# A change to a kernel

A Trainium2 kernel in Tile for eight cores. Each change is traced through the code before it is run; then its result is given, and at the end why.

## The inputs

From the reference program:

~~~python
D_MODEL = 1024
BATCH = 1
SEQ = 256
DEPTH = 2
GRID_W = 64
CTX_LEN = 256
RMS_EPS = 1e-6
N_MOD = 9
D_FF = 2816
POOL_WINDOWS = (2, 4, 8, 16)
POOL_GROUPS = len(POOL_WINDOWS)
POOL_DIM = D_MODEL // 2
POOL_GROUP_DIM = POOL_DIM // POOL_GROUPS
MLA_HEADS = D_MODEL // 128
QK_NOPE_DIM = 64
QK_ROPE_DIM = 32
QK_HEAD_DIM = QK_NOPE_DIM + QK_ROPE_DIM
V_HEAD_DIM = 64
Q_LORA_RANK = 768
KV_LORA_RANK = 256
ROPE_AXIS_DIM = QK_ROPE_DIM // 2
ROPE_THETA = 10000.0
ATTN_SCALE = 1.0 / math.sqrt(QK_HEAD_DIM)
QBLOCK = 128
AB_IN_DIM = POOL_DIM + Q_LORA_RANK + KV_LORA_RANK + QK_ROPE_DIM
AB_OUT_DIM = POOL_DIM + MLA_HEADS * V_HEAD_DIM
CONV_DIM = D_MODEL
CONV_WIDTH = 3
N_EVEN = (DEPTH + 1) // 2
N_ODD = DEPTH // 2
kernel_name = 'hybrid_pool_mla_shortconv_dit_block'
_drawn_inputs = setup_float32
def setup_float32(seed: int = 0) -> dict:
    key = jax.random.key(0)
    ks = jax.random.split(key, 24)
    def nrm(k, shape, scale):
        return jax.random.normal(k, shape, jnp.float32) * scale
    D, F = D_MODEL, D_FF
    return {
        'x': nrm(ks[0], (BATCH, SEQ, D), 1.0),
        'c': nrm(ks[1], (BATCH, D), 1.0),
        'ctx': nrm(ks[2], (BATCH, CTX_LEN, D), 1.0),
        'c_ctx': nrm(ks[3], (D,), 1.0),
        'norm_g': 1.0 + nrm(ks[4], (DEPTH, 3, D), 0.02),
        'w_mod': nrm(ks[5], (DEPTH, D, N_MOD * D), 0.5 * D ** -0.5),
        'b_mod': nrm(ks[6], (DEPTH, N_MOD * D), 0.02),
        'ffn_w_gate': nrm(ks[7], (DEPTH, 2, D, F), D ** -0.5),
        'ffn_w_up': nrm(ks[8], (DEPTH, 2, D, F), D ** -0.5),
        'ffn_w_down': nrm(ks[9], (DEPTH, 2, F, D), F ** -0.5),
        'ab_w_in': nrm(ks[10], (N_EVEN, D, AB_IN_DIM), D ** -0.5),
        'pool_w': nrm(ks[11], (N_EVEN, POOL_GROUPS, POOL_GROUP_DIM, POOL_GROUP_DIM), POOL_GROUP_DIM ** -0.5),
        'pool_scale': 1.0 + nrm(ks[12], (N_EVEN, POOL_DIM), 0.1),
        'q_norm_g': 1.0 + nrm(ks[13], (N_EVEN, Q_LORA_RANK), 0.02),
        'w_uq': nrm(ks[14], (N_EVEN, Q_LORA_RANK, MLA_HEADS * QK_HEAD_DIM), Q_LORA_RANK ** -0.5),
        'kv_norm_g': 1.0 + nrm(ks[15], (N_EVEN, KV_LORA_RANK), 0.02),
        'w_ukv': nrm(ks[16], (N_EVEN, KV_LORA_RANK, MLA_HEADS * (QK_NOPE_DIM + V_HEAD_DIM)), KV_LORA_RANK ** -0.5),
        'ab_w_out': nrm(ks[17], (N_EVEN, AB_OUT_DIM, D), AB_OUT_DIM ** -0.5),
        'conv_w_in': nrm(ks[18], (N_ODD, D, 3 * CONV_DIM), D ** -0.5),
        'conv_w': nrm(ks[19], (N_ODD, CONV_WIDTH, CONV_DIM), CONV_WIDTH ** -0.5),
        'conv_w_out': nrm(ks[20], (N_ODD, CONV_DIM, D), CONV_DIM ** -0.5),
        'final_norm_g': 1.0 + nrm(ks[21], (D,), 0.02),
    }
def setup_float32(seed=0):
    import zlib
    import numpy as np
    out = dict(_drawn_inputs(seed))
    spreads = {}
    factors = {'ctx': 4.654,
     'norm_g': 3.898,
     'q_norm_g': 8.0,
     'w_uq': 2.669,
     'kv_norm_g': 8.0,
     'final_norm_g': 2.765}
    for name, (base, spread) in spreads.items():
        noise = np.random.default_rng([zlib.crc32(name.encode()), seed]).standard_normal(out[name].shape)
        drawn = base * np.exp(spread * noise) if base else spread * noise
        out[name] = __import__('jax').numpy.asarray(drawn.astype(out[name].dtype))
    for name, factor in factors.items():
        out[name] = (out[name] * factor).astype(out[name].dtype)
    return out
def setup_inputs():
    return {k: jnp.asarray(v).astype(jnp.bfloat16) for k, v in setup_float32(0).items()}
~~~

## The kernel

This version passes the check below. Parts that the changes do not touch are left out, as marked.

~~~python
import math
import numpy as np
import ml_dtypes
from concourse import mybir
import concourse.bass as bass
BF = mybir.dt.bfloat16
FH = mybir.dt.float16
F32 = mybir.dt.float32
I32 = mybir.dt.int32
AF = mybir.ActivationFunctionType
ALU = mybir.AluOpType
AX = mybir.AxisListType
GROUPS = [list(range(8))]
ALL = ("core_a", "core_b", "hbm")
EPS = 1e-6
SCALE = 1.0 / math.sqrt(96.0)
FB = 2
W1, W2, WM = 16, 8, 12
T = 16
def input_shard_spec():
    return {
        "x": (None, ALL, None),
# ... lines 23 to 36 left out
def _perm():
    return np.array([32 * R + 16 * h + t for h in range(2) for R in range(8) for t in range(T)])
def _rope():
    tok = np.arange(256)
    f = np.power(np.float32(10000.0), -np.arange(0, 16, 2, dtype=np.float32) / np.float32(16))
    ar = (tok // 64)[:, None].astype(np.float32) * f
    ac = (tok % 64)[:, None].astype(np.float32) * f
    cos = np.concatenate([np.cos(ar), np.cos(ar), np.cos(ac), np.cos(ac)], 1)
    sin = np.concatenate([np.sin(ar), np.sin(ar), np.sin(ac), np.sin(ac)], 1)
    return cos.astype(np.float32), sin.astype(np.float32)
# ... lines 47 to 59 left out
def kernel(tc, ins, outs):
    E = mybir.EngineType
    with tc.manual_schedule(engines={E.PE, E.DVE, E.Activation, E.Pool, E.SP}):
        _body(tc, ins, outs)
def _body(tc, ins, outs):
    nc = tc.nc
    out = outs[0]
    P = 128
# ... lines 68 to 71 left out
    two = np.tile(np.eye(32), (2, 2))
    sel_d = nc.inline_tensor(np.concatenate([np.tile(np.eye(T), (8, 1)), np.concatenate([two, 0 * two], 0)], 1).astype(bf), name="c_sel")
# ... lines 74 to 78 left out
    with tc.sbuf_pool(name="sb", bufs=1) as sb, tc.psum_pool(name="ps", bufs=1) as pp:
        V, A, TE, G = nc.vector, nc.scalar, nc.tensor, nc.gpsimd
        def tile(shape, dt, name):
            return sb.tile(list(shape), dt, name=name)
        def rot(shape, dt, name, bufs=2):
            return sb.tile(list(shape), dt, name=name, tag=name, bufs=bufs)
        def ptile(shape, dt, tag):
            return pp.tile(list(shape), dt, name="ps_" + tag, tag=tag, bufs=2 if tag in "gu" else 1)
        def after(dma, ins_):
            tc.add_manual_dep(dma.ins, ins_.ins.name, mybir.DependencyInfo(mybir.DependencyClass.Sync, mybir.DependencyReason.DATA), reason="pace")
        shared = []
        def rtile(shape, dt, name):
            t = tile(shape, dt, name)
            shared.append(t)
            return t
        NMOD = (32, 64, 24, 24, 24, 24)
        r_mod = [rtile([P, 8, n], F32, f"r_mod{i}") for i, n in enumerate(NMOD)]
        NU, NR = 14, 14
# ... lines 97 to 122 left out
        def load_mod(w, l, k, c0, c1, step=1024):
            for c in range(c0, c1, step):
                nc.sync.dma_start(out=w[:, c:c + step], in_=ins["w_mod"][l, :, k * 3072 + c:k * 3072 + c + step])
# ... lines 126 to 136 left out
        def load_ffn(l, i, dd=512, pairs=""):
            wg = rot([P, 8, 352], BF, "wg", FB)
            wu = rot([P, 8, 352], BF, "wu", FB)
            wd = rot([P, 3, 1024], BF, "wd", FB)
            def gen():
                for w, src in ((wg, "ffn_w_gate"), (wu, "ffn_w_up")):
                    name = "gu"[w is wu]
                    cuts = [(q, 2) for q in range(0, 8, 2)] if name in pairs else [(q, 1) for q in range(8)]
                    if name == "u" and pairs == "U":
                        cuts = ((0, 2), (2, 2), (4, 1), (5, 1), (6, 1), (7, 1))
                    for q, kk in cuts:
                        yield nc.sync.dma_start(out=w[:, q:q + kk, :],
                                                in_=ins[src][l, i, q * P:(q + kk) * P, :].rearrange("(k p) f -> p k f", p=P))
                for c in range(0, 1024, dd):
                    for j in range(3):
                        m = P if j < 2 else 96
                        yield nc.sync.dma_start(out=wd[0:m, j, c:c + dd], in_=ins["ffn_w_down"][l, i, j * P:j * P + m, c:c + dd])
            return (wg, wu, wd), gen()
# ... lines 155 to 197 left out
        with tc.collective(replica_groups=GROUPS, shared_outs=[t[:] for t in shared], sems=nsem) as cc:
            sems = iter(cc.sems)
            def gather(dst, src, pattern, **sizes):
                s = next(sems)
                inc = cc.remote_dma_broadcast_einops(dst, src, remote_sem=s, repeat=pattern, sizes=sizes)
                cc.wait_inc(s, inc, acquire=[dst])
            def scatter(dst, src, pattern, **sizes):
                s = next(sems)
                inc = cc.remote_dma_broadcast_einops(dst, src, remote_sem=s, rearrange=pattern, sizes=sizes)
                cc.wait_inc(s, inc, acquire=[dst])
            iu, ip = iter(r_u), iter(r_p)
            FC = ((0, 128), (1, 128), (2, 96))
            t3 = lambda ap: ap.rearrange("p (r t) -> p r t", t=T)
            def bc8(ap, n=T):
                return ap.unsqueeze(2).to_broadcast([P, 8, n])
# ... lines 213 to 216 left out
            msend = [tile([P, n], F32, f"modsend{i}") for i, n in enumerate(NMOD)]
            def mod_mm(idx, w, at, cols, j0, j1, tag="u", defer=False):
                n = (j1 - j0) * cols
                pm = ptile([P, 2 * n], F32, tag)
                for j in range(j0, j1):
                    o = 2 * cols * (j - j0)
                    TE.matmul(pm[:, o:o + 2 * cols], w[:, j * P:(j + 1) * P], scv[:, 0:2 * cols], start=True, stop=True)
                f = lambda: V.tensor_reduce(out=msend[idx][:, at // 2:at // 2 + n], in_=pm[:].rearrange("p (n w) -> p n w", w=2), axis=AX.X, op=ALU.add)
                return f if defer else f()
            def mod_send(idx):
                gather(r_mod[idx][:], msend[idx][:], "R p f -> S p R f")
            def mod_sum(idx):
                md = tile([P, NMOD[idx]], F32, f"modsum{idx}")
                V.tensor_reduce(out=md[:], in_=r_mod[idx][:].rearrange("p r f -> p f r"), axis=AX.X, op=ALU.add)
                return md
            bT, last = {}, {}
            SH, GS, GT = {}, {}, {}
            def ss_coef(key, l, k, m):
                mb = tile([P, 16], F32, "mb" + "%d%d%s" % key)
                V.tensor_tensor(out=mb[:], in0=m, in1=bT[l][:, k * 24:k * 24 + 16], op=ALU.add)
                gs = tile([P, 8], F32, "gs" + "%d%d%s" % key)
                V.scalar_tensor_tensor(out=gs[:], in0=mb[:, 8:16], scalar=1.0, in1=ng(l, k), op0=ALU.add, op1=ALU.mult)
                GS[key], SH[key] = gs[:], mb[:, 0:8]
            def gate_coef(key, l, k, m, mul):
                g2 = tile([P, 8], F32, "gt" + "%d%d%s" % key)
                V.tensor_tensor(out=g2[:], in0=m, in1=bT[l][:, k * 24 + 16:k * 24 + 24], op=ALU.add)
                if mul != 1.0:
                    V.tensor_scalar(out=g2[:], in0=g2[:], scalar1=mul, scalar2=None, op0=ALU.mult)
                GT[key] = g2[:]
# ... lines 246 to 260 left out
            def square(h):
                sq = rot([P, 8, T], BF, "sq", 4)
                V.tensor_tensor(out=sq[:], in0=h[:], in1=h[:], op=ALU.mult)
                return sq
            def mean_sq(sq):
                pms = ptile([P, T], F32, "st")
                TE.matmul(pms[:], epsl[:, 0:P], epsl[:, P:P + T], start=True, stop=False)
                for c in range(8):
                    TE.matmul(pms[:], ones[:], sq[:, c, :], start=False, stop=(c == 7))
                return pms
            def mean_sq2(sq):
                pms = ptile([P, 2 * T], F32, "st")
                TE.matmul(pms[:], epsl[:, 0:P], epsl[:, P:P + 2 * T], start=True, stop=False)
                for c in range(8):
                    TE.matmul(pms[:], ones[:], sq[:, c, :, :].rearrange("p a t -> p (a t)"), start=False, stop=(c == 7))
                return pms[:, 0:T], pms[:, T:2 * T]
            def stats(h):
                return mean_sq(square(h))
            def rs_b(rs):
                return rs[:].unsqueeze(1).to_broadcast([P, 8, T])
            def scaled(h, key):
                hg = rot([P, 8, T], F32, "hn", 4)
                V.tensor_tensor(out=hg[:], in0=h[:], in1=bc8(GS[key]), op=ALU.mult)
                return hg
            def norm_tail(*jobs, mid=None):
                normed(*((hg[:], hg, pms) for hg, pms, key in jobs), mid=mid)
                us = rot([P, len(jobs), 8, T], FH, "us%d" % len(jobs), 4 if len(jobs) == 1 else 1)
                for i, (hg, pms, key) in enumerate(jobs):
                    V.tensor_tensor(out=us[:, i], in0=hg[:], in1=bc8(SH[key]), op=ALU.add)
                last["own"] = us
                out = [send_u(us[:, i]) for i in range(len(jobs))]
                return out if len(jobs) > 1 else out[0]
            def norm_own(hg, pms, key, out):
                normed((hg[:], hg, pms))
                V.tensor_tensor(out=out, in0=hg[:], in1=bc8(SH[key]), op=ALU.add)
# ... lines 296 to 310 left out
            def send_u(us):
                d = next(iu)
                gather(d[:].rearrange("p r c t -> p r (c t)"), us.rearrange("p c t -> p (c t)"), "R p f -> S p R f")
                return d
            def sum_up(d):
                y = ptile([P, 8, T], F32, "y")
                for c in range(8):
                    TE.matmul(y[:, c, :], d[c // 4][:, (c % 4) * P:(c % 4 + 1) * P], sel[:, 0:T], start=True, stop=True)
                return y
            def update(h, d, gkey, y=None):
                y = sum_up(d) if y is None else y
                tmp = rot([P, 8, T], F32, "tmp")
                i = V.tensor_tensor(out=tmp[:], in0=y[:], in1=bc8(GT[gkey]), op=ALU.mult)
                V.tensor_tensor(out=h[:], in0=h[:], in1=tmp[:], op=ALU.add)
                return i
            def down(pairs, n, tag="o"):
                po = ptile([P, 512], F32, "o%d" % n if tag == "o" else tag)
                for i, (a, b) in enumerate(pairs):
                    TE.matmul(po[:], a, b[:, n * 512:(n + 1) * 512], start=(i == 0), stop=(i == len(pairs) - 1))
                return po
            def push(po, n, d, eng):
                pt = rot([P, 512], FH, "part%d" % n)
                i = (A.copy if eng is A else V.tensor_copy)(out=pt[:], in_=po[:])
                scatter(d[n][:], pt[:], "R (S t) f -> S (R t) f", t=T)
                last["push"] = i
            class Half:
                def __init__(self, u, w, tag="y"):
                    self.tag = tag
                    self.u, (self.wg, self.wu, self.wd) = u, w
                    self.sg = rot([P, 3, P], F32, "sg")
                    self.hh = rot([P, 3, P], FH, "hh")
                def mm(self, ps, w, ch, m):
                    for k in range(8):
                        TE.matmul(t3(ps), w[:, k, ch * P:ch * P + m], self.u[:, :, k, :], start=(k == 0), stop=(k == 7))
                def g(self, a=0, b=3):
                    if a == 0:
                        self.pg = ptile([P, 3, P], F32, "g")
                    for ch, m in FC[a:b]:
                        self.mm(self.pg[0:m, ch, :], self.wg, ch, m)
                    if b == 3:
                        A.activation(out=self.sg[:, 0:2, :], in_=self.pg[:, 0:2, :], func=AF.Silu)
                        A.activation(out=self.sg[0:96, 2, :], in_=self.pg[0:96, 2, :], func=AF.Silu)
                def up(self):
                    self.up_mm(0)
                    self.up_mm(1)
                    self.up_hh()
                    self.up_mm(2)
                def up_mm(self, ch):
                    if ch == 0:
                        self.pu = ptile([P, 2, P], F32, "u")
                    if ch < 2:
                        self.mm(self.pu[:, ch, :], self.wu, ch, P)
                        return
                    pv = ptile([96, P], F32, self.tag)
                    self.mm(pv[:], self.wu, 2, 96)
                    V.scalar_tensor_tensor(out=self.hh[0:96, 2, :], in0=pv[:], scalar=1.0 / 16, in1=self.sg[0:96, 2, :],
                                           op0=ALU.mult, op1=ALU.mult)
                def up_hh(self):
                    V.scalar_tensor_tensor(out=self.hh[:, 0:2, :], in0=self.pu[:], scalar=1.0 / 16, in1=self.sg[:, 0:2, :],
                                           op0=ALU.mult, op1=ALU.mult)
                def down(self, d):
                    for n in range(2):
                        push(down([(self.hh[0:m, ch, :], self.wd[0:m, ch, :]) for ch, m in FC], n), n, d, A)
                def down_both(self, d):
                    po = [ptile([P, 512], F32, "o%d" % n) for n in range(2)]
                    for n, ch in ((0, 0), (0, 1), (1, 0), (0, 2), (1, 1), (1, 2)):
                        m = FC[ch][1]
                        TE.matmul(po[n][:], self.hh[0:m, ch, :], self.wd[0:m, ch, n * 512:(n + 1) * 512], start=(ch == 0), stop=(ch == 2))
                        if ch == 2:
                            push(po[n], n, d, A)
            def warm(n, tag="g", w=P):
                d = ptile([P, 512], F32, tag)
                for _ in range(n):
                    TE.matmul(d[:, 0:w], ones[:], warmer[:, 0:w], start=True, stop=True)
            identh = tile([P, P], FH, "identh")
            px = ptile([P, 8, 64], BF, "g")
# ... lines 387 to 402 left out
            def mod0(j0, j1):
                for j in range(j0, j1):
                    TE.matmul(pm[:].rearrange("p a b c -> p (a b c)")[:, 4 * j:4 * j + 4], wm0[0][:, j * P:(j + 1) * P], scv[:, 0:4], start=True, stop=True)
            mod0(0, 8)
            st4 = ptile([P, 64], F32, "st")
            TE.matmul(st4[:], epsl[:, 0:P], epsl[:, P:P + 64], start=True, stop=False)
            for c in range(8):
                TE.matmul(st4[:], ones[:], sq4[:, c, :], start=False, stop=(c == 7))
# ... lines 411 to 427 left out
            def sum0(s, si):
                V.tensor_reduce(out=m0[s][:], in_=r_mod[0][:].rearrange("p r (f a) -> p a f r", a=2)[:, si], axis=AX.X, op=ALU.add)
# ... lines 430 to 445 left out
            V.tensor_copy(out=identh[:], in_=ident[:])
            warm(10, w=512)
            H = {n: Half(u0[n], w_a0, "o1") for n, s in order}
            rp = {n: next(ip) for n, s in order}
# ... lines 450 to 454 left out
            H["hB"].up()
            mod_mm(1, wm0[0], 0, 2, 16, 24, "y")
            H["hB"].down(rp["hB"])
            mod_mm(1, wm0[1], 32, 2, 0, 24, "st")
            mod_send(1)
            H["gA"].g()
# ... lines 461 to 470 left out
            def coefs1(s, si):
                gate_coef((0, 0, s), 0, 0, m1v[:, 0:8, si], 8.0)
                ss_coef((0, 1, s), 0, 1, m1v[:, 8:24, si])
# ... lines 474 to 516 left out
            class KV:
                def __init__(self, i):
                    self.i, self.n = i, 2 * T
                    self.pz = ptile([P, 4, 2 * T], F32, "g")
                def z(self, u):
                    a, b = ((0, 64), (32, 96))[self.i]
                    rows = (slice(0, 64), slice(64, 128))[self.i]
                    for c in range(2):
                        for k in range(8):
                            TE.matmul(t3(self.pz[:, c, :]), w_kv[:, k, c * P:(c + 1) * P], u[:, :, k, :], start=(k == 0), stop=(k == 7))
                    for k in range(8):
                        TE.matmul(t3(self.pz[rows, 2, :]), wkr[:, k, a:b], u[:, :, k, :], start=(k == 0), stop=(k == 7))
                def zev(self):
                    n = self.n
                    self.sq = tile([P, 2, n], BF, f"kvsq{self.i}")
                    A.activation(out=self.sq[:], in_=self.pz[:, 0:2, :], func=AF.Square)
                    self.hz = tile([P, 2, n], F32, f"kvhz{self.i}")
                    self.last = A.copy(out=self.hz[:], in_=self.pz[:, 0:2, :])
                    if self.i == 0:
                        self.kt = tile([64, n], FH, "kvkt")
                        V.tensor_tensor(out=self.kt[:], in0=self.pz[0:64, 2, :], in1=ktab[:], op=ALU.mult)
                    else:
                        A.copy(out=snd[self.i][64:128, 2, :], in_=self.pz[64:128, 2, :])
                def ss(self, tag):
                    n = self.n
                    self.ps = ptile([P, n], F32, tag)
                    TE.matmul(self.ps[:], epsl[:, 0:P], epsl[:, P:P + n], start=True, stop=False)
                    for c in range(2):
                        TE.matmul(self.ps[:], ones4[:], self.sq[:, c, :], start=False, stop=(c == 1))
                    if self.i == 0:
                        TE.matmul(self.pz[64:128, 3, :], sel[0:64, 16:80], self.kt[:], start=True, stop=True)
                        A.copy(out=snd[0][64:128, 2, :], in_=self.pz[64:128, 3, :])
                def norm(self, fill=()):
# ... lines 550 to 564 left out
                def keys(self, tag):
                    r, n, o = r_kv[self.i], self.n, 256 * self.i
                    pk = ptile([P, 8, n], F32, tag)
                    for c in range(3):
                        TE.matmul(pk[:], wk3[:, c, :], r[:, :, c, :], start=(c == 0), stop=(c == 2))
                    A.copy(out=kx[:, o:o + 8 * n], in_=pk[:].rearrange("p r t -> p (r t)"))
                def gap(self):
                    n = self.n
                    self.zv = tile([P, 2, 8, n], FH, f"kvzv{self.i}")
                    G.tensor_copy(out=self.zv[:], in_=r_kv[self.i][:, :, 0:2, :].rearrange("p r c t -> p c r t"))
                def vals(self, tag, copy):
                    n, o = self.n, 256 * self.i
                    nb, z = 8 * n // P, self.zv[:].rearrange("p c r t -> p c (r t)")
                    pv = ptile([P, nb, 64], F32, tag)
                    for b in range(nb):
                        for c in range(2):
                            TE.matmul(pv[:, b, :], z[:, c, b * P:(b + 1) * P], wv[:, c, :], start=(c == 0), stop=(c == 1))
                    copy(out=vt[:, o // P:o // P + nb, :], in_=pv[:])
            zp = tile([P, 2, P], FH, "zp")
            zw = tile([P, 2, 64], FH, "zw")
            def zq(h):
                pz = ptile([96, P], F32, "o%d" % h)
                for k in range(8):
                    TE.matmul(t3(pz[:]), w_q[:, k, :], uh[h][:, :, k, :], start=(k == 0), stop=(k == 7))
                zs = rot([96, P], FH, "zqs")
                A.copy(out=zs[:], in_=pz[:])
                gather(r_zq[h][:], zs[:], "R p f -> S p R f")
                sq = rot([96, P], BF, "sqq")
                A.activation(out=sq[:], in_=pz[:], func=AF.Square)
                return sq
            sss = tile([P, 2], F32, "sss")
            def ssq(*sq):
                ps = ptile([P, 2], F32, "st")
                for h in range(2):
                    TE.matmul(ps[:, h:h + 1], sq[h][:], ones4[0:96, 0:1], start=True, stop=True)
                return ps
            def ssq_send(ps):
                i = V.tensor_copy(out=sss[:], in_=ps[:])
                gather(r_ss[:], sss[:], "R p f -> S p R f")
                return i
            def pool_z(h):
                pz = ptile([P, P], F32, "u")
                for k in range(8):
                    TE.matmul(t3(pz[:]), w_pl[:, k, :], uh[h][:, :, k, :], start=(k == 0), stop=(k == 7))
                A.copy(out=zp[:, h, :], in_=pz[:])
            def pool_w():
                pw = ptile([P, 2, 64], F32, "y")
                for h in range(2):
                    TE.matmul(pw[:, h, :], zp[:, h, :], wpool[:], start=True, stop=True)
                A.copy(out=zw[:], in_=pw[:])
            wm1 = [None] * 3
            wci = tile([P, 8, 3, P], BF, "wci")
            wco = tile([P, 1024], BF, "wco")
            def load_l1(k, n=384):
                wm1[k] = rot([P, 3072], BF, "wm", 3)
                for c in range(0, 3072, n):
                    yield nc.sync.dma_start(out=wm1[k][:, c:c + n], in_=ins["w_mod"][1, :, k * 3072 + c:k * 3072 + c + n])
            def load_more():
                for c in range(1152, 3072, 384):
                    yield nc.sync.dma_start(out=wm0[2][:, c:c + 384], in_=ins["w_mod"][0, :, 2 * 3072 + c:2 * 3072 + c + 384])
                yield nc.sync.dma_start(out=wpool[:], in_=ins["pool_w"][0, 0])
                yield nc.sync.dma_start(out=band[:], in_=band_d[bass.ds(pid, 1), :, :, :].rearrange("o p h f -> (o p) h f"))
                yield nc.sync.dma_start(out=wo[0:64, :], in_=ins["ab_w_out"][0, bass.ds(pid * 64 + 512, 64), :])
                yield nc.sync.dma_start(out=wo[64:128, :], in_=ins["ab_w_out"][0, bass.ds(pid * 64, 64), :])
            def load_conv():
                n = 2
                for j in (1, 2, 0):
                    for k in range(0, 8, n):
                        yield nc.sync.dma_start(out=wci[:, k:k + n, j, :], in_=ins["conv_w_in"][0, k * P:(k + n) * P, bass.ds(pid * 128 + j * 1024, 128)]
                                                .rearrange("(k p) f -> p k f", p=P))
            def load_wco():
                for c in (0, 512):
                    yield nc.sync.dma_start(out=wco[:, c:c + 512], in_=ins["conv_w_out"][0, :, c:c + 512])
            def run(gen, n=99, gate=None):
                for i in range(n):
                    dma = next(gen, None)
                    if dma is None:
                        return
                    if gate is not None and i == 0:
                        after(dma, gate)
            sqA = zq(0)
            sqB = zq(1)
            ug = tile([P, 2, 8, T], FH, "ug")
            norm_own(hg, st, (0, 1, "g"), ug[:, 0])
            gate_coef((0, 1, "h"), 0, 1, m1v[:, 24:32, 0], 1.0)
            pool_z(0)
            for k in range(2):
                A.activation(out=wk3[:, k, 0:64], in_=wukv[:, k, 0:64], func=AF.Copy, scale=kvg[:, k:k + 1])
                A.activation(out=wv[:, k, :], in_=wukv[:, k, 64:128], func=AF.Copy, scale=kvg[:, k:k + 1])
            yg = sum_up(rp["gB"])
            ps_ss = ssq(sqA, sqB)
            update(hT["gB"], rp["gB"], (0, 0, "g"), yg)
            run(load_more(), gate=ssq_send(ps_ss))
            w_b0, g_b0 = load_ffn(0, 1, pairs="u")
            run(g_b0)
            run(load_l1(0))
            sq, hg = square(hT["gB"]), scaled(hT["gB"], (0, 1, "g"))
            ycat = tile([P, 256], FH, "ycat")
            qx = tile([P, 256], FH, "qx")
            def q_of(h):
                pq = ptile([P, P], F32, "u")
                for c in range(8):
                    TE.matmul(pq[:], wq[:, c, :], r_zq[h][:, c, :], start=(c == 0), stop=(c == 7))
                return lambda: V.tensor_tensor(out=qx[:, h * P:(h + 1) * P], in0=pq[:], in1=qtab[:, h * P:(h + 1) * P], op=ALU.mult)
            KH = KV(0)
            KH.z(uo)
            KH.zev()
            stB = mean_sq(sq)
            q0 = q_of(0)
            KH.ss("y")
            q1 = q_of(1)
            norm_own(hg, stB, (0, 1, "g"), ug[:, 1])
            warm(5, "o0")
            KG = KV(1)
            KG.z(ug)
            KG.zev()
            KH.norm()
            def rs_q():
                x, y, r, q, z, m = (tile([P, 2], F32, "rq_" + n) for n in "xyrqzm")
                return [z[:, 0:1], z[:, 1:2], m[:, 0:1], m[:, 1:2]], (
                    lambda: V.tensor_reduce(out=x[:], in_=r_ss[:].rearrange("p r h -> p h r"), axis=AX.X, op=ALU.add),
                    lambda: V.tensor_scalar(out=x[:], in0=x[:], scalar1=1.0 / 3.0 / SCALE / SCALE, scalar2=EPS / SCALE / SCALE, op0=ALU.mult, op1=ALU.add),
                    lambda: V.tensor_scalar(out=y[:].bitcast(I32), in0=x[:].bitcast(I32), scalar1=-0.5, scalar2=1594953728.0, op0=ALU.mult, op1=ALU.add),
                    lambda: V.tensor_tensor(out=r[:], in0=x[:], in1=y[:], op=ALU.mult),
                    lambda: V.tensor_tensor(out=r[:], in0=r[:], in1=y[:], op=ALU.mult),
                    lambda: V.scalar_tensor_tensor(out=q[:], in0=r[:], scalar=-2.2533052, in1=r[:], op0=ALU.add, op1=ALU.mult),
                    lambda: V.scalar_tensor_tensor(out=z[:], in0=q[:], scalar=2.2825189, in1=y[:], op0=ALU.add, op1=ALU.mult),
                    lambda: V.tensor_scalar(out=m[:], in0=z[:], scalar1=-1.0, scalar2=None, op0=ALU.mult))
            s_ps, pr, ri, prT, mx = {}, {}, {}, {}, {}
            def scores(h, i):
                if i == 0:
                    s_ps[h] = ptile([P, 512], F32, "g")
                TE.matmul(s_ps[h][:, i * 256:(i + 1) * 256], qx[:, h * P:(h + 1) * P], kx[:, i * 256:(i + 1) * 256], start=True, stop=True)
            def smax(h, i):
                mx[h, i] = tile([P, 1], F32, f"mx{h}{i}")
                V.reduce_max(out=mx[h, i][:], in_=s_ps[h][:, i * 256:(i + 1) * 256], axis=AX.X)
            def soft(h):
                nmx = tile([P, 1], F32, f"nmx{h}")
                V.scalar_tensor_tensor(out=nmx[:], in0=mx[h, 0][:], scalar=mx[h, 1][:], in1=rsq[2 + h], op0=ALU.max, op1=ALU.mult)
                pr[h] = tile([P, 512], FH, f"pr{h}")
                sm = tile([P, 1], F32, f"sm{h}")
                A.activation(out=pr[h][:], in_=s_ps[h][:], func=AF.Exp, bias=nmx[:], scale=rsq[h], accum_out=sm[:])
                ri[h] = (sm, tile([P, 1], F32, f"ri{h}"))
            def prob(h):
                pT = ptile([P, 4, P], FH, "u")
                for j in range(4):
                    TE.transpose(pT[:, j, :], pr[h][:, j * P:(j + 1) * P], identh[:])
                return pT
            rb = {}
            def recip(h):
                V.reciprocal(out=ri[h][1][:], in_=ri[h][0][:])
            dgs = [tile([P, P], FH, f"dg{h}") for h in range(2)]
            def diag(h):
                V.tensor_scalar(out=dgs[h][:], in0=identh[:], scalar1=ri[h][1][:], scalar2=1.0 / (1.0 / 1024.0), op0=ALU.mult, op1=ALU.mult)
            def bcast(h):
                pb = ptile([64, P], F32, "g")
                TE.matmul(pb[:], ones[:, 0:64], dgs[h][:], start=True, stop=True)
                rb[h] = rot([P, 8, T], F32, "tmp")[0:64].rearrange("p c t -> p (c t)")
                A.copy(out=rb[h], in_=pb[:])
            def prob_ev(h, pT, copy):
                prT[h] = tile([P, 4, P], FH, f"prT{h}")
                copy(out=prT[h][:], in_=pT[:])
            def pv(h):
                o_ps = ptile([64, P], F32, ("y", "st")[h])
                for j in range(4):
                    TE.matmul(o_ps[:], vt[:, j, :], prT[h][:, j, :], start=(j == 0), stop=(j == 3))
                return lambda: V.tensor_tensor(out=ycat[0:64, h * P:(h + 1) * P], in0=o_ps[:], in1=rb[h], op=ALU.mult)
            def proj(h, eng):
                for n in range(2):
                    push(down([(ycat[:, h * P:(h + 1) * P], wo[:])], n, "og"[h]), n, d[h], eng[n])
            warm(3, "o0")
            KG.ss("st")
            pool_z(1)
            rsq, steps = rs_q()
            q0()
            KG.norm(steps)
            for f in steps[-2:]:
                f()
            q1()
            KH.keys("o1")
            warm(8, "o0")
            pool_w()
            mod_mm(2, wm0[2], 0, 1, 0, 24, "st")
            mod_send(2)
            scores(0, 0)
            scores(1, 0)
            smax(0, 0)
            smax(1, 0)
            KH.gap()
            py = ptile([64, 256], F32, "o0")
            for h in range(2):
                TE.matmul(py[:], zw[:, h, :], band[:, h, :], start=(h == 0), stop=(h == 1))
            V.tensor_scalar(out=ycat[64:128, :], in0=py[:], scalar1=tabB[0:64, 85:86], scalar2=None, op0=ALU.mult)
            KG.keys("y")
            scores(0, 1)
            KG.gap()
            smax(0, 1)
            scores(1, 1)
            KH.vals("o1", A.copy)
            soft(0)
            warm(16, "o0")
            smax(1, 1)
            soft(1)
            KG.vals("y", V.tensor_copy)
            warm(4, "o0")
            pT0 = prob(0)
            recip(0)
            prob_ev(0, pT0, V.tensor_copy)
            diag(0)
            pT1 = prob(1)
            bcast(0)
            y0 = pv(0)
            recip(1)
            prob_ev(1, pT1, V.tensor_copy)
            diag(1)
            y0()
            bcast(1)
            y1 = pv(1)
            y1()
            d = [next(ip), next(ip)]
            proj(0, (A, V))
            proj(1, (A, V))
            md2 = mod_sum(2)
            ss_coef((0, 2, "h"), 0, 2, md2[:, 0:16])
            gate_coef((0, 2, "h"), 0, 2, md2[:, 16:24], 8.0)
            warm(14, "o0")
            A.activation(out=junk[:, 1:2], in_=junk[:, 0:1], func=AF.Silu)
            HN = ("hA", "hB")
            class Late:
                def __init__(self, d, gkey, key, n="hB"):
                    self.d, self.gkey, self.key, self.n = d, gkey, key, n
                def a(self):
                    update(hT[self.n], self.d, self.gkey)
                    self.sq, self.hg = square(hT[self.n]), scaled(hT[self.n], self.key)
                def b(self):
                    self.st = mean_sq(self.sq)
                def c(self, mid=None):
                    return norm_tail((self.hg, self.st, self.key), mid=mid)
            i = update(hT["hA"], d[0], (0, 1, "h"))
            w_a1, g_a1 = load_ffn(1, 0, dd=256)
            run(g_a1, 4, gate=i)
            run(load_l1(1))
            run(g_a1)
            w_b1, g_b1 = load_ffn(1, 1)
            red = [mod_mm(3, wm1[0], 0, 1, 0, 24, defer=True)]
            warm(6, "o0")
            sq, hg = square(hT["hA"]), scaled(hT["hA"], (0, 2, "h"))
            for f in red:
                f()
            stA = mean_sq(sq)
            us = [norm_tail((hg, stA, (0, 2, "h")))]
            late = Late(d[1], (0, 1, "h"), (0, 2, "h"))
            late.a()
            warm(24)
            mod_send(3)
            def late_mod(k):
                def f():
                    mod_mm(3 + k, wm1[k], 0, 1, 0, 24)
                    mod_send(3 + k)
                    warm(6)
                return f
            def late_coefs(k):
                def f():
                    md = mod_sum(3 + k)
                    ss_coef((1, k, "h"), 1, k, md[:, 0:16])
                    gate_coef((1, k, "h"), 1, k, md[:, 16:24], 64.0 if k == 1 else 8.0)
                return f
            def ffn_stage(us, w, gkey, key, late, mid=None, end=None, first=True, L=Late):
                X = Half(us[0], w)
                d = [next(ip), next(ip)]
                if hasattr(late, "sq"):
                    late.b()
                    us.append(late.c())
                    warm(8 if first else 5)
                    X.g()
                    X.up()
                else:
                    X.g(0, 2)
                    late.a()
                    X.g(2, 3)
                    X.up_mm(0)
                    late.b()
                    X.up_mm(1)
                    us.append(late.c(X.up_hh))
                    X.up_mm(2)
                X.down_both(d[0])
                if mid:
                    mid()
                Y = Half(us[1], w)
                Y.g()
                LA = L(d[0], gkey, key, "hA")
                if first:
                    LA.a()
                Y.up_mm(0)
                Y.up_mm(1)
                Y.up_hh()
                if first:
                    LA.b()
                    a = LA.c(lambda: Y.up_mm(2))
                else:
                    Y.up_mm(2)
                    LA.a()
                Y.down_both(d[1])
                if not first:
                    LA.b()
                    a = LA.c()
                if end:
                    end()
                else:
                    warm(W1)
                return [a], L(d[1], gkey, key)
            us, late = ffn_stage(us, w_b0, (0, 2, "h"), (1, 0, "h"), late, late_coefs(0), late_mod(1))
            g_conv = load_conv()
            run(g_conv, 9, gate=last["push"])
            def mid1():
                run(load_l1(2), gate=last["push"])
                run(g_conv, 2)
                late_coefs(1)()
            us, late = ffn_stage(us, w_a1, (1, 0, "h"), (1, 1, "h"), late, mid1, late_mod(2))
            zc = tile([P, 258], FH, "zc")
            V.memset(zc[:], 0.0)
            identf = tile([P, P], F32, "identf")
            V.tensor_copy(out=identf[:], in_=ident[:])
            selw = tile([P, 240], BF, "selw")
            V.memset(selw[:], 0.0)
            V.tensor_copy(out=selw[:, 112:128], in_=sel[:, 0:T])
            selm = tile([P, 8, T], F32, "selm")
            V.tensor_scalar(out=selm[:], in0=sel[:, 0:T].unsqueeze(1).to_broadcast([P, 8, T]), scalar1=1.0 / 1024.0, scalar2=None, op0=ALU.mult)
            nat = lambda ap, h: ap.rearrange("p (r h t) -> p h r t", h=2, t=T)[:, h]
            taps = tile([P, 3, P], FH, "taps")
            for w in range(3):
                G.tensor_scalar(out=taps[:, w, :], in0=identh[:], scalar1=tabB[:, 82 + w:83 + w], scalar2=None, op0=ALU.mult)
            bg = tile([P, 2, P], F32, "bg")
            for h in range(2):
                pc = [ptile([P, P], F32, t) for t in ("g", "u", "g")]
                for j in (1, 2, 0):
                    for k in range(8):
                        TE.matmul(t3(pc[j][:]), wci[:, k, j, :], us[h][:, :, k, :], start=(k == 0), stop=(k == 7))
                    if j == 1:
                        cg = tile([P, P], F32, f"cg{h}")
                        i = A.copy(out=cg[:], in_=pc[1][:])
                    if (h, j) == (0, 1):
                        run(g_conv, gate=i)
                        late.a()
                    if (h, j) == (0, 2):
                        late.b()
                        us.append(late.c())
                        late_coefs(2)()
                if h == 0:
                    run(g_b1, 5, gate=i)
                i = V.tensor_tensor(out=nat(zc[:, 1:257], h), in0=t3(pc[2][:]), in1=t3(cg[:]), op=ALU.mult)
                A.copy(out=bg[:, h, :], in_=pc[0][:])
                warm((16, 0)[h], "o0")
                if h == 0:
                    run(load_wco(), gate=i)
                    run(g_b1, 6)
            yb = tile([P, 2, P], FH, "yb")
            d = [next(ip), next(ip)]
            yc = []
            for h in range(2):
                yc.append(ptile([P, P], F32, ("st", "y")[h]))
                for w in range(3):
                    TE.matmul(t3(yc[h][:]), taps[:, w, :], nat(zc[:, w:w + 256], h), start=(w == 0), stop=(w == 2))
                V.scalar_tensor_tensor(out=yb[:, h, :], in0=yc[h][:], scalar=1.0 / 64, in1=bg[:, h, :], op0=ALU.mult, op1=ALU.mult)
            for h in range(2):
                for n in range(2):
                    push(down([(yb[:, h, :], wco[:])], n, "og"[h]), n, d[h], (A, V)[n])
                if h == 0:
                    run(g_b1, gate=last["push"])
            warm(16, "o0")
            rT = tile([P, 4, P], F32, "rT")
            rh = {n: rT[:, i, :] for i, n in enumerate(("hB", "hA", "g", "f"))}
            wide = {}
            for n, ap in (("g", GT[(1, 2, "h")]), ("f", fg)):
                wide[n] = tile([P, 8, T], F32, "wide_" + n)
                G.tensor_copy(out=wide[n][:], in_=bc8(ap))
            def rows(tag, i, *aps):
                ps = ptile([P, len(aps), P], F32, tag)
                for j, ap in enumerate(aps):
                    TE.transpose(ps[:, j, :], ap.rearrange("p c t -> p (c t)"), identf[:])
                A.copy(out=rT[:, i:i + len(aps), :], in_=ps[:])
            update(hT["hA"], d[0], (1, 1, "h"))
            sq = square(hT["hA"])
            hg = scaled(hT["hA"], (1, 2, "h"))
            warm(11, "o0")
            st = mean_sq(sq)
            warm(4)
            us = [norm_tail((hg, st, (1, 2, "h")))]
            rows("u", 1, hT["hA"][:], wide["g"][:], wide["f"][:])
            late = Late(d[1], (1, 1, "h"), (1, 2, "h"))
            late.a()
            warm(10)
            rows("u", 0, hT["hB"][:])
            class Fin:
                def __init__(self, d, gkey, key, n="hB"):
                    self.d, self.n, self.h = d, n, HN.index(n)
                def a(self):
                    y = ptile([P, P], F32, "g")
                    for c in range(8):
                        TE.matmul(y[:], selw[:, 112 - T * c:240 - T * c], self.d[c // 4][:, (c % 4) * P:(c % 4 + 1) * P], start=(c == 0), stop=(c == 7))
                    t, self.hg = (tile([P, P], F32, f"{n}{self.h}") for n in ("ft", "fg"))
                    self.ss = tile([P, 1], F32, f"fss{self.h}")
                    V.tensor_tensor(out=t[:], in0=y[:], in1=rh["g"], op=ALU.mult)
                    V.tensor_tensor(out=t[:], in0=t[:], in1=rh[self.n], op=ALU.add)
                    V.scalar_tensor_tensor(out=self.hg[:], in0=t[:], scalar=1.0, in1=t[:], op0=ALU.mult, op1=ALU.mult, accum_out=self.ss[:])
                    V.tensor_tensor(out=self.hg[:], in0=t[:], in1=rh["f"], op=ALU.mult)
                def b(self):
                    self.st = ptile([P, 1], F32, "st")
                    TE.matmul(self.st[:], epsl[:, 0:P], epsl[:, P:P + 1], start=True, stop=False)
                    TE.matmul(self.st[:], selm[:].rearrange("p c t -> p (c t)"), self.ss[:], start=False, stop=True)
                def c(self, mid=None):
                    y, r, q = (tile([P, 1], F32, f"{n}{self.h}") for n in ("fy", "fr", "fq"))
                    V.tensor_scalar(out=y[:].bitcast(I32), in0=self.st[:].bitcast(I32), scalar1=-0.5, scalar2=1594953728.0, op0=ALU.mult, op1=ALU.add)
                    V.tensor_scalar(out=r[:], in0=self.st[:], scalar1=y[:], scalar2=y[:], op0=ALU.mult, op1=ALU.mult)
                    V.tensor_scalar(out=self.hg[:], in0=self.hg[:], scalar1=y[:], scalar2=None, op0=ALU.mult)
                    V.scalar_tensor_tensor(out=q[:], in0=r[:], scalar=-2.2533052, in1=r[:], op0=ALU.add, op1=ALU.mult)
                    fs = tile([P, P], BF, f"fs{self.h}")
                    V.scalar_tensor_tensor(out=fs[:], in0=q[:].to_broadcast([P, P]), scalar=2.2825189, in1=self.hg[:], op0=ALU.add, op1=ALU.mult)
                    gather(r_fin[self.h][:].rearrange("p (c f) -> p c f", c=8), fs[:], "R (c t) f -> S (R t) c f", c=8)
                    nc.sync.dma_start(out=out[0].rearrange("(r h t) d -> h r t d", h=2, t=T)[self.h], in_=r_fin[self.h][:])
            us, late = ffn_stage(us, w_b1, (1, 2, "h"), None, late, first=False, L=Fin)
            late.a()
            warm(12)
            late.b()
            warm(12)
            late.c()
~~~

## The check

Each version is built for the chip and then run in the instruction-level simulator with its race detector on. The run must end, and the outputs must be finite and agree with the reference within bounds. A version can fail by a data race, a semaphore race, a deadlock, NaN or inf, wrong values, a read of memory that it has not written, or a refusal by the build. The simulator fills memory that was never written with NaN and refuses most reads of bytes that still belong to an earlier tile. Tile gives a tile its slot at its first write; tiles of one tag take their slots in the order in which the code first writes them, while other ready work may be reordered; a deadlock over slots is found when the kernel is built.

## Change 1, to the kernel above

~~~diff
--- before.py
+++ after.py
@@ -806,15 +806,13 @@
             run(load_l1(1))
             run(g_a1)
             w_b1, g_b1 = load_ffn(1, 1)
-            red = [mod_mm(3, wm1[0], 0, 1, 0, 24, defer=True)]
-            warm(6, "o0")
             sq, hg = square(hT["hA"]), scaled(hT["hA"], (0, 2, "h"))
-            for f in red:
-                f()
+            mod_mm(3, wm1[0], 0, 1, 0, 15)
             stA = mean_sq(sq)
             us = [norm_tail((hg, stA, (0, 2, "h")))]
             late = Late(d[1], (0, 1, "h"), (0, 2, "h"))
             late.a()
+            mod_mm(3, wm1[0], 30, 1, 15, 24)
             warm(24)
             mod_send(3)
             def late_mod(k):
@@ -835,7 +833,7 @@
                 if hasattr(late, "sq"):
                     late.b()
                     us.append(late.c())
-                    warm(8 if first else 5)
+                    warm(4 if first else 5)
                     X.g()
                     X.up()
                 else:
~~~

### Trace

1. The hunks, in order.
   - Hunk 1 drops the deferred `mod_mm(3, wm1[0], 0, 1, 0, 24, defer=True)`, the list `red` and its loop, and `warm(6, "o0")`. It adds `mod_mm(3, wm1[0], 0, 1, 0, 15)` after `square`/`scaled`, and `mod_mm(3, wm1[0], 30, 1, 15, 24)` after `late.a()`. Touched: `wm1[0]`, `msend[3]`, PSUM tag "u" (one more tile), tag "o0" (one tile fewer).
   - Hunk 2 makes `warm(8 ...)` into `warm(4 ...)` when `first` holds. Touched: PSUM tag "g".

2. Do the two calls fill `msend[3]` exactly? `n = (j1 - j0) * cols` and the output is `msend[idx][:, at // 2:at // 2 + n]`.
   - Call 1: n = 15, columns 0:15. Call 2: `at // 2` = 15, n = 9, columns 15:24.
   - `NMOD[3]` is 24, so all columns are written once, without a gap. The earlier pair for index 1 uses the same unit: 16 columns first, then `at` = 32, start 16, n = 48, end 64.

3. Are the matmul indices right? `o = 2 * cols * (j - j0)`.
   - Call 1: j = 0 writes pm 0:2, j = 7 writes 14:16, j = 14 writes 28:30 of 30.
   - Call 2: j = 15 writes 0:2 and reads `w` 1920:2048; j = 19 writes 8:10; j = 23 writes 16:18 of 18 and reads 2944:3072, the last columns of the 3072-wide tile.
   - The reduce views pm as (n, 2), giving 15 and 9 results. The moving operand stays `scv[:, 0:2]`.

4. Does `start=True` on each small matmul destroy neighbours in the bank? The Trainium skill's PSUM page says the flag clears written-bits over the bank and quadrants, not data. Every column pair here is one complete matmul with `stop=True` and nothing accumulates afterwards, so the earlier pairs keep their values. "u" tiles sit in their own banks, so an accumulation open under "y" or "st" is not reached.

5. Can the "u" slots block? The tag has two. First writes run pT0, pT1, pm1, pm2, then `self.pu` of X.
   - pm1 takes pT0's slot, freed by `prob_ev(0, ...)`. pm2 takes pT1's, freed by `prob_ev(1, ...)`, already ahead on VectorE. X's `pu` takes pm1's, freed by the first reduce, which precedes `norm_tail`.
   - Later uses only change slot parity: Y's `pu`, `late_mod`, `pc[1]`, `rows("u", ...)`. Each predecessor has its reader earlier in program order. No circle forms.

6. Is there a cycle between engines, now that the first reduce is not deferred?
   - TensorE: `sum_up` for hA, 15 matmuls, `stA`, `sum_up` for hB, 9 matmuls, `warm(24)`.
   - VectorE: update hA, `square`, `scaled`, reduce 1, norm, update hB, `square`, `scaled`, reduce 2.
   - Reduce 1 waits on the 15 matmuls, which wait on `wm1[0]` and the slot only. `stA` waits on `sq`, computed before reduce 1. The hB `sum_up` needs bank "y", freed by the hA update. Reduce 2 waits on the 9 matmuls. Every edge points backwards in this order.

7. Is `wm1[0]` still intact for the late matmuls? It comes from `rot(..., "wm", 3)`, loaded by `run(load_l1(0))` well before. The subsequent printed tiles of this tag are `wm1[1]` and `wm1[2]`. With wm0's three loads before (partly left out), a three-deep rotation does not return to `wm1[0]` after only two further tiles; Tile would in any case hold the slot for its readers.

8. Does `mod_send(3)` read before reduce 2 finishes? It follows the second call in the code, and its gather reads all of `msend[3][:]`, so Tile adds waits on both reduces. The semaphore draws keep their order: `send_u` for hA first, then `mod_send(3)`. Increments, sizes and `r_mod[3]` are unchanged, so no wait meets a different count. The consumer `late_coefs(0)` runs after the send.

9. Does a removed line carry a needed wait? `warm` writes a PSUM tile nobody reads, so the absent "o0" tile and the four fewer "g" matmuls feed no value. The next "o0" and "g" tiles wait on earlier occupants through Tile. `red` has no later printed use, and `f()` runs at once since `defer` defaults to False.

10. Weighing. Indices, slots, queue order and semaphore order all close; the arithmetic for each column is the same. The riskiest new access is the second reduce into `msend[3][:, 15:24]` just before the broadcast, closed by `at // 2` = 15 and by `mod_send(3)` standing after it. `normed` is left out, but it receives the same arguments as before. The forecast is a pass.

Verdict before the run: it passes the check (chance of passing: 95 in 100).

### Result

The version passed the check.

## Why change 1 passed

A near version read memory that it had not written, or went out of bounds:

~~~text
concourse.bass_interp.WorkerFailure: Worker process crashed during simulation: 2 (exit code 1), 3 (exit code 1), 4 (exit code 1), 5 (exit code 1), 6 (exit code 1), 7 (exit code 1), 8 (exit code 1)
Worker 2 raised RuntimeError: Attempt to read data for sbuf tensor modsend3_245 (id: 93) accessed memory that's partially uninitialized
(The other workers' errors are in this exception's `raised`, and on stderr.)
~~~

From that version to this one:

~~~diff
--- before.py
+++ after.py
@@ -813,5 +813,5 @@
             late = Late(d[1], (0, 1, "h"), (0, 2, "h"))
             late.a()
-            mod_mm(3, wm1[0], 0, 1, 15, 24)
+            mod_mm(3, wm1[0], 30, 1, 15, 24)
             warm(24)
             mod_send(3)
~~~

The place most likely to break was the second call's start column. `mod_mm` stores its sums at `msend[idx][:, at // 2:at // 2 + n]`, so `at` counts twice the column.

With `mod_mm(3, wm1[0], 0, 1, 0, 15)`, n = 15 fills columns 0:15. With `mod_mm(3, wm1[0], 30, 1, 15, 24)`, `at // 2` = 15 and n = 9 fill 15:24. Together they cover the 24 columns that `NMOD` gives index 3, each once, before `mod_send(3)` reads all of `msend[3][:]`.

The near version passed `at` = 0. Its nine sums then went to columns 0:9, over the first call's, and columns 15:24 were never written. The send read the whole tile, and the message names exactly that tile: `modsend3_245`, "partially uninitialized".

The rule is in the code (`at // 2`); the check's NaN fill and read test, stated in the check section, show a miss. The near version was not run on a chip; by the code, its send would carry wrong sums in columns 0:9 and nine columns that the kernel never wrote.

The split also keeps every partial product: j runs 0 to 14, then 15 to 23.

The trace in hindsight. Step 2 decided it: columns 0:15 and 15:24 fill the 24 without gap or overlap, which is where the near version failed.

Recounted: call 1 uses 30 PSUM columns, call 2 uses 18; j = 23 reads `w` 2944:3072.

Step 7 leans partly on left-out lines for the earlier "wm" loads, and step 10 on the unseen `normed`; the passing run settles both for the simulator. The slot order of step 5 and the queue order of step 6 are settled likewise.

To carry over. When one call that fills a send buffer is split in two, work out the written column range of each call from its offset argument, including any division inside the helper, and check that the ranges cover everything the send reads.
